# A change to a kernel

A Trainium2 kernel in raw Bass. Each change is traced through the code before it is run; then its result is given, and at the end why.

## The inputs

From the reference program:

~~~python
D_MODEL = 1024
BATCH = 1
SEQ = 256
DEPTH = 2
HEAD_DIM = 64
N_MOBA_HEADS = D_MODEL // (2 * HEAD_DIM)
N_DSA_HEADS = D_MODEL // (2 * HEAD_DIM)
MOBA_WIDTH = N_MOBA_HEADS * HEAD_DIM
DSA_WIDTH = N_DSA_HEADS * HEAD_DIM
MIX_WIDTH = MOBA_WIDTH + DSA_WIDTH
ROPE_THETA = 500000.0
ROPE_DIM = HEAD_DIM // 4
MOBA_BLOCK = 256
MOBA_TOPK = 3
MOBA_Q_CHUNK = 32
N_IDX_HEADS = 8
IDX_DIM = 64
DSA_TOPK = 256
DSA_Q_CHUNK = 64
D_FF = 2816
CONV_WIDTH = 3
NORM_EPS = 1e-6
N_MOD = 6
PROJ_WIDTH = 3 * MOBA_WIDTH + 3 * DSA_WIDTH + N_IDX_HEADS * IDX_DIM + IDX_DIM + N_IDX_HEADS
D_MIX = D_MODEL
S5_WIDTH = D_MIX // 2
S5_GROUP_CH = 16
S5_GROUPS = S5_WIDTH // S5_GROUP_CH
S5_STATE = 64
S5_CHUNK = 128
GLA_WIDTH = D_MIX - S5_WIDTH
GLA_HEADS = 4
GLA_DK = GLA_WIDTH // 2
GLA_HEAD_K = GLA_DK // GLA_HEADS
GLA_HEAD_V = GLA_WIDTH // GLA_HEADS
GLA_GATE_RANK = 16
GLA_GATE_TAU = 16.0
GLA_CHUNK = 64
IN_COLS = S5_WIDTH + 2 * GLA_DK + 2 * GLA_WIDTH + GLA_GATE_RANK
N_EXPERTS = 8
def setup_inputs(seed=0):
    out = dict(first_inputs(seed))
    for name, value in second_inputs(seed + 1).items():
        if name != "x":
            out[name + "_2"] = value
    return out
def setup_inputs(seed=0):
    import zlib
    import numpy as np
    out = dict(_drawn_inputs(seed))
    spreads = {}
    factors = {'g_post_mix': 3.225,
     'g_pre_ffn': 2.961,
     'b_conv': 3.409,
     'g_post_ffn': 4.053,
     'mod_b_2': 3.206,
     's5_lam_re_2': 64.0,
     's5_lam_im_2': 33.832,
     's5_log_dt_2': 35.912,
     's5_b_re_2': 35.408,
     's5_b_im_2': 54.616,
     's5_c_re_2': 43.696,
     's5_c_im_2': 38.544,
     's5_b_glu_2': 64.0,
     'gla_b_alpha_2': 8.0,
     'gla_head_gain_2': 5.808,
     'ln_mix_b_2': 2.721,
     'moe_b_router_2': 5.621,
     'ln_ffn_b_2': 2.839}
    for name, (base, spread) in spreads.items():
        noise = np.random.default_rng([zlib.crc32(name.encode()), seed]).standard_normal(out[name].shape)
        drawn = base * np.exp(spread * noise) if base else spread * noise
        out[name] = jnp.asarray(drawn.astype(out[name].dtype))
    for name, factor in factors.items():
        out[name] = (out[name] * factor).astype(out[name].dtype)
    return out
~~~

## The kernel

This version passes the check below. Parts that the changes do not touch are left out, as marked.

~~~python
import math
import numpy as np
import concourse.bass as bass
from concourse import mybir
F32 = mybir.dt.float32
F32R = mybir.dt.float32r
U8 = mybir.dt.uint8
ALU = mybir.AluOpType
ACT = mybir.ActivationFunctionType
AX = mybir.AxisListType
P = 128
D = 1024
S = 256
NT = S // P
KD = D // P
# ... lines 16 to 20 left out
TOPK = S // 4
# ... lines 22 to 24 left out
NE = 8
CW = 256
# ... lines 27 to 33 left out
SLOT = KD * CW
NEG = -1e30
LOWEST = -3e38
TSPAN = 32
# ... lines 38 to 43 stand in the diff
MW = 2 * CW
GROUPS = FF[3] // MW
# ... lines 46 to 55 left out
STEP = {what: j for j, what in enumerate(TURN)}
# ... lines 57 to 69 left out
LN_FFN = 88
def s5_rotated(l, u):
    return ("s5_h_dve" if u in DVE_UNITS else "s5_h", l, u)
def unit_heads(t, n):
    return [4 * (n // 2) + n % 2, 4 * (n // 2) + n % 2 + 2] if t else [n, n + 2, n + 4, n + 6]
# ... lines 75 to 79 left out
    key = np.arange(S)
    query = p[:, None] + P * np.arange(NT)[None, :]
    causal = np.where(key[None, None, :] <= query[:, :, None], 0.0, NEG).astype(np.float32)
    levels = np.zeros((P, len(LEVELS), P), np.float32)
    for n, half in enumerate(LEVELS):
# ... lines 85 to 105 left out
        self.count, self.at, self.owner = {}, {}, {}
    def of(self, engine):
        return Done(self, engine)
    def until(self, *event):
        return self.sems[event[0]], self.known[event]
# ... lines 111 to 116 left out
        self.signals, self.engine, self.last = signals, engine, None
    def begin(self):
        self.before = dict(self.signals.count)
# ... lines 120 to 126 left out
        s.at[event] = s.count[name]
        self.last = (s.sems[name], s.count[name])
# ... lines 129 to 135 left out
        s.at[event] = s.count[name]
# ... lines 137 to 147 left out
    return ("pe_tile", "up", l, 0, 2 * g + 1) if key[4] else ("pe_used", "up", l, g)
# ... lines 149 to 199 left out
def program(nc, A, out, sems, known):
    sig = Signals(sems, known)
    until, within = sig.until, sig.within
    sb = lambda name, cols, dt=F32: nc.alloc_sbuf_tensor(name, [P, cols], dt)[:, :]
    parts = {}
    def sb_split(name, cols):
        t = sb(name, cols)
        parts[name] = nc.alloc_sbuf_tensor_at(name + "_part", [P, cols], F32R, offset=nc.sbuf_base - 4 * cols)
        return t
    def split(ap):
        return bass.AP(parts[ap.tensor.name], ap.offset, ap.ap)
    def whole(ap):
        return split(ap).bitcast(F32)
# ... lines 213 to 216 left out
    hT = sb_split("hT", KD * S).rearrange("p (k s) -> p k s", k=KD)
    ring = sb_split("ring", SLOTS * SLOT)
    mod_gate = sb("mod_gate", 3 * D).rearrange("p (m d) -> p m d", m=3)
    mod_col = sb("mod_col", 2 * 48).rearrange("p (b c) -> p b c", b=2)
    fused = sb("fused", 2 * KD).rearrange("p (b c) -> p b c", b=2)
    scale_col = sb("scale_col", 2 * KD).rearrange("p (b c) -> p b c", b=2)
    mod_acc = sb("mod_acc", CW)
    gate_pick = sb("gate_pick", 4 * P).rearrange("p (b c) -> p b c", b=4)
# ... lines 225 to 232 stand in the diff
    sin = sb("sin_sb", NT * 8).rearrange("p (t f) -> p t f", t=NT)
    levels = sb("levels_sb", len(LEVELS) * P, U8).rearrange("p (n i) -> p n i", n=len(LEVELS))
    parity = sb("parity_sb", P)
    before = sb("before_sb", NE * NE).rearrange("p (a b) -> p a b", a=NE)
    ones = sb("ones", P)
    prow = sb_split("prow", 6 * P).rearrange("p (n c) -> p n c", n=6)
# ... lines 239 to 242 left out
    s5p = sb("s5p", 2 * 5 * 16).rearrange("p (l v j) -> p l v j", l=2, v=5)
    s5t = sb("s5t", 12 * 16).rearrange("p (v j) -> p v j", v=12)
# ... lines 245 to 252 left out
    class Carve:
        def __init__(self, at=0):
            self.at = at
        def __call__(self, pattern, **sizes):
            n = math.prod(sizes.values())
            v = region[:, self.at:self.at + n]
            self.at += n
            assert self.at <= REGION, self.at
            names = " ".join(sizes)
            return v.rearrange(f"p ({names}) -> p {names}", **dict(list(sizes.items())[:-1])) if len(sizes) > 1 else v
    c1 = Carve()
    proj = c1("", t=NT, n=PROJ1)
    qk = c1("", b=4, c=4, s=S)
    kiT = c1("", s=S)
    kidup = c1("", t=NT, n=P)
    idx_r = c1("", b=2, s=512)
# ... lines 269 to 283 stand in the diff
    uT = c2("", c=4, s=S)
    gqT = c2("", c=2, s=S)
# ... lines 286 to 304 left out
    w_hi = [low("", n=SLOT), low("", n=SLOT), high("", n=SLOT), high("", n=SLOT)]
    hf_hi = [prow.rearrange("p n c -> p (n c)")[:, i * S:(i + 1) * S] for i in range(2)] + [low("", s=S), low("", s=S)]
    assert low.at <= work_at and high.at <= REGION
    hT_hi = xn.rearrange("p t d -> p (t d)").rearrange("p (k s) -> p k s", k=KD)
# ... lines 309 to 330 left out
    place = cm("", t=NT, n=TURNS + 1)
    weight = cm("", t=NT, n=TURNS + 1)
# ... lines 333 to 338 stand in the diff
    def slot(key):
        i = where[key] % SLOTS
        return ring[:, i * SLOT:(i + 1) * SLOT]
    def loaded(key, r=None):
        i = where[key]
        n = 16 * (i // SLOTS + 1)
        return sems[f"slot_loaded{i % SLOTS}"], n if r is None else r * (16 * CHUNKS // SLOTS) + n
# ... lines 346 to 354 left out
    def source(key, turn=None):
# ... lines 356 to 383 left out
    def chunk(key):
        _, k, n = source(key)
        return slot(key)[:, 0:k * n].rearrange("p (k n) -> p k n", k=k)
    def hi_part(key):
# ... lines 388 to 393 stand in the diff
        return moe_hi[where[key] % SLOTS].rearrange("p (k n) -> p k n", k=k), chunk(key)
# ... lines 395 to 406 left out
    with nc.Block() as block:
        @block.tensor
        def _(pe):
# ... lines 410 to 413 left out
            def bank(key, freed, among=None):
                among = among or usable[0]
                b = among[turn[0] % len(among)]
                turn[0] += 1
                if user[b]:
                    pe.wait_ge(*until(*user[b]))
                user[b] = freed
                bank_of[key] = b
                return psum[b]
# ... lines 423 to 426 left out
                m.then_inc(*done("pe_tile", *key))
# ... lines 428 to 446 left out
                m.then_inc(*done("pe_tile", "columns", l, part))
# ... lines 448 to 452 left out
                m.then_inc(*done("pe_tile", "gate", l, h))
# ... lines 454 to 473 left out
                            m.then_inc(*done("pe_tile", "norm", l, stage, b))
# ... lines 475 to 481 left out
            def first_projections(l):
# ... lines 483 to 491 left out
                        m.then_inc(*done("pe_tile", "norm_t", l, t, b))
                def hT_half(t):
                    pe.wait_ge(*until("hT", l, "t", t, 2))
                    pe.wait_ge(*until("hTd", l, "t", t, 3))
                def half(i, t):
                    n, o = first[i]
                    key = ("in", l, n)
                    pe.wait_ge(*loaded(key))
# ... lines 500 to 504 left out
                        m.then_inc(*done("pe_tile", *key))
# ... lines 506 to 513 left out
            def in_tokens(l, n, among=None):
                key = ("in", l, n)
                pe.wait_ge(*loaded(key))
                w = chunk(key)
                nn = w.shape[2]
                o = bank(key, ("in_out", l, n), among).rearrange("p (t n) -> p t n", t=NT)
                for t in range(NT):
                    for k in range(KD):
# ... lines 522 to 527 stand in the diff
                w = chunk(key)
                nn = w.shape[2]
                o = bank(key, ("in_out", l, n), among).rearrange("p (t n) -> p t n", t=NT)
# ... lines 531 to 535 left out
                m.then_inc(*done("pe_tile", *key))
            def qk_tiles(l, b, c0, evac, among=None):
                for i in range(2):
                    transposes(("qk", l, b, evac, i), ("qk_out", l, evac, i),
                               [(j * S + t * P, proj[:, t, c0 + (2 * i + j) * P:c0 + (2 * i + j + 1) * P])
                                for j in range(2) for t in range(NT)], among)
            def indexer(l):
                pe.wait_ge(*until("rope", l, 2))
# ... lines 544 to 560 stand in the diff
                    pe.wait_ge(*until("c_second"))
                ada_bank(l + 1, "mix", ADA_BANK)
                for u in range(len(UNITS1) + 2):
                    if u < len(UNITS1):
                        g, t, n = UNITS1[u]
                        kn = (t + 1) * P
# ... lines 567 to 578 left out
                        m.then_inc(*done("pe_tile", "sc", l, u))
# ... lines 580 to 609 left out
                        m.then_inc(*done("pe_tile", "pv", l, u - 2))
# ... lines 611 to 636 left out
            def product(o, a_hi, a_lo, b_hi, b_lo, start, stop):
                nc.tensor.matmul(o, split(a_hi), split(b_hi), start=start, stop=False, skip_group_check=True)
                nc.tensor.matmul(o, split(a_lo), split(b_hi), start=False, stop=False, skip_group_check=True)
                return nc.tensor.matmul(o, split(a_hi), split(b_lo), start=False, stop=stop, skip_group_check=True)
# ... lines 641 to 658 left out
                                last.then_inc(*done("pe_tile", "up", l, 0, 2 * g + i))
# ... lines 660 to 716 left out
                norm_tiles(l, "mix", b_turned)
# ... lines 718 to 730 left out
                    m.then_inc(*done("pe_tile", "lg", l))
# ... lines 732 to 740 left out
                                    m.then_inc(*done("pe_tile", "bu", l, u, r))
# ... lines 742 to 763 left out
                                    m.then_inc(*done("pe_tile", "s5o", l, u))
# ... lines 765 to 796 left out
                    m.then_inc(*done("pe_tile", "glu", l, b))
# ... lines 798 to 809 left out
                            m.then_inc(*done("pe_tile", "off", l, par))
# ... lines 811 to 823 left out
                                    m.then_inc(*done("pe_tile", "lv", l, n, par))
# ... lines 825 to 834 left out
                    m.then_inc(*done("pe_tile", "go", l, t))
# ... lines 836 to 916 left out
                m.then_inc(*done("pe_tile", "places"))
# ... lines 918 to 934 left out
                             start=True, stop=True).then_inc(*done("pe_tile", "cT"))
# ... lines 936 to 944 left out
            norm_tiles(0, "mix")
# ... lines 946 to 948 left out
            for l in range(LAYERS):
                if l < 2:
                    if l == 0:
                        hT_ready(l, "mix")
                        ada_bank(0, 1, 7)
# ... lines 954 to 968 stand in the diff
                    usable[0] = range(8)
# ... lines 970 to 992 left out
                    m.then_inc(*done("pe_tile", "router"))
# ... lines 994 to 997 left out
        def _(sp):
            sp.dma_start(ident, A["const_ident"]).then_inc(*sig_sp.dma("ident_loaded"))
            sp.dma_start(crow[0:KD, :], A["c"][0].rearrange("(k p) -> k p", p=P)).then_inc(*sig_sp.dma("c_rows", 0))
# ... lines 1001 to 1089 left out
                    pool.wait_ge(*until("pe_tile", "s5o", l, u - 2))
# ... lines 1091 to 1116 left out
                    pool.wait_ge(*(until("pe_tile", "norm", nl, nstage, 3) if t else until("norm_turned", nl, nstage)))
# ... lines 1118 to 1155 left out
        def _(act):
            done = sig_act
            def tile(*key):
                act.wait_ge(*until("pe_tile", *key))
                return psum[bank_of[key]]
            def run(out_, in_, func, *event, **kw):
                return nc.scalar.activation(out_, in_, func, **kw).then_inc(*done(*event))
# ... lines 1163 to 1186 left out
                        act.wait_ge(*until("pe_tile", "norm_t", l, t, b))
# ... lines 1188 to 1193 left out
            def norm_split(l):
# ... lines 1195 to 1198 left out
                for b in (0, 2):
                    p_ = tile("norm", l, "ffn", b)
                    for i in range(2):
                        k = 2 * b + i
                        run(hT[:, k, :], p_[:, i * S:(i + 1) * S], ACT.Identity, "hT_half", l, "ffn", b, i,
                            scale=scale[:, k:k + 1], bias=shift[:, k:k + 1])
                    act.wait_ge(*done.prev())
                    high_part(b)
                    act.wait_ge(*until("hTd", l, "ffn", b + 1))
                    high_part(b + 1)
            def in_out(l, n):
# ... lines 1210 to 1212 left out
            def post_squares(l, stage, t):
                act.wait_ge(*until(*y_ready(l, stage, t)))
                act.wait_ge(*done.prev())
                for c in range(2):
                    i = 2 * t + c
                    if c:
# ... lines 1219 to 1238 stand in the diff
                    norm_halves(l)
                else:
                    norm_out(l, "mix")
                if l == 0:
# ... lines 1243 to 1251 stand in the diff
                            p_ = tile("qk", l, 0, "qi", j)
# ... lines 1253 to 1267 stand in the diff
                        run(qk[:, b, 2 * j:2 * j + 2, :].rearrange("p c s -> p (c s)"), p_, ACT.Copy, "qk_out", l, name, j,
                            scale=0.125 if b == 1 else 1.0)
                for u, (g, t, n) in enumerate(UNITS1):
                    if g == 1 and (t, n) == (0, 0):
                        for b, name in ((0, "dq"), (3, "dk")):
                            for j in range(2):
                                p_ = tile("qk", l, b, name, j)
                                run(qk[:, b, 2 * j:2 * j + 2, :].rearrange("p c s -> p (c s)"), p_, ACT.Copy, "qk_out", l, name, j,
                                    scale=0.125 if b == 0 else 1.0)
                    act.wait_ge(*until("att_max", l, u))
                    if u >= 2:
                        act.wait_ge(*until("pe_tile", "pT", l, u - 2))
                    kn = (t + 1) * P
                    heads = unit_heads(t, n)
# ... lines 1282 to 1409 left out
                act.wait_ge(*until("pe_tile", "router"))
# ... lines 1411 to 1448 left out
            def ffn(l):
                groups = ffn_groups(l)
                for g in range(groups):
# ... lines 1452 to 1456 left out
                    for f in (2 * g, 2 * g + 1):
                        p_ = tile("up", l, 0, f)
                        if l < 2:
                            if g:
                                act.wait_ge(*until("up_act", l, 0, f - 2))
                            run(ffn_tmp[:, f % 2, :], p_[:, 0:S], ACT.Identity, "tap", l, f,
                                scale=col(l, "w_conv", 1, 44 + f), bias=col(l, "b_conv", 1, f))
# ... lines 1464 to 1466 left out
                        if l < 2:
                            run(ffn_tmp[:, 2 + f % 2, :], ffn_tmp[:, f % 2, :], ACT.Gelu_apprx_tanh, "up_act", l, 0, f)
                        else:
                            run(ffn_tmp[:, 2 + f % 2, :], p_[:, 0:S], ACT.Silu, "up_act", l, 0, f)
# ... lines 1471 to 1476 stand in the diff
            run(c_act.rearrange("p b k -> p (b k)"), p_[:, 0:2 * KD], ACT.Silu, "c_raw")
            act.wait_ge(*until("prow_zero"))
            n_rows = 0
            for l in range(LAYERS):
                if l == 2:
                    for i, name in enumerate(("ln_ffn_g_2", "ln_ffn_b_2")):
                        at = LN_FFN + 8 * i
                        act.dma_start(prow[at:at + 8, 1, :], A[name][0].rearrange("(r p) -> r p", p=P)).then_inc(*done.dma("param_dma", l, name, 0))
                for name, r in (PROW if l < 2 else PROW2).items():
# ... lines 1486 to 1496 left out
                    at = 0
                    while at < n:
# ... lines 1499 to 1502 left out
                        act.dma_start(dst, src[at:at + take]).then_inc(*done.dma("param_dma", l, name, at))
# ... lines 1504 to 1546 left out
        def _(dve):
            done = sig_dve
            v = nc.vector
            def tile(*key):
                dve.wait_ge(*until("pe_tile", *key))
                return psum[bank_of[key]]
            def after():
                dve.wait_ge(*done.prev())
            chain = [0]
            def link():
                chain[0] += 1
                return done("dve_chain", chain[0])
# ... lines 1559 to 1572 left out
                    dve.wait_ge(*until("pe_tile", "gate", l, h - 2))
# ... lines 1574 to 1606 left out
                v.tensor_tensor(split(chunk(key)), chunk(key), whole(hi_part(key)), ALU.subtract).then_inc(*done("w_lo", *key))
# ... lines 1608 to 1622 left out
            def norm_halves(l):
                scale, shift = modulation(l, "mix")
                for t in range(NT):
                    if t:
                        scaled(l, "mix", t)
                    for b in (1, 3):
                        dve.wait_ge(*until("pe_tile", "norm_t", l, t, b))
                        p_ = psum[bank_of["norm", l, "mix", b]]
                        for i in range(2):
                            k = 2 * b + i
                            v.tensor_scalar(hT[:, k, t * P:(t + 1) * P], p_[:, i * S + t * P:i * S + t * P + P],
                                            scale[:, k:k + 1], shift[:, k:k + 1], ALU.mult, ALU.add)\
                                .then_inc(*(done("hTd", l, "t", t, b) if i else link()))
            def norm_split(l):
                scale, shift = modulation(l, "ffn")
                def low_part(b):
                    dve.wait_ge(*until("hT_hi", l, b))
                    h = hT[:, 2 * b:2 * b + 2, :]
                    v.tensor_tensor(split(h), h, whole(hT_hi[:, 2 * b:2 * b + 2, :]), ALU.subtract).then_inc(*done("hT_lo", l, b))
                for b in (1, 3):
                    p_ = tile("norm", l, "ffn", b)
                    for i in range(2):
                        k = 2 * b + i
                        v.tensor_scalar(hT[:, k, :], p_[:, i * S:(i + 1) * S], scale[:, k:k + 1], shift[:, k:k + 1], ALU.mult, ALU.add)\
                            .then_inc(*(done("hTd", l, "ffn", b) if i else link()))
                    low_part(b - 1)
                    low_part(b)
            def rope(l, c0, heads, *event):
                a = proj[:, :, c0:c0 + heads * HD].rearrange("p t (h d) -> p t h d", d=HD)
                x1, x2 = a[:, :, :, 0:8], a[:, :, :, 8:16]
                for t in range(NT):
# ... lines 1654 to 1656 left out
                    ta, tb, tc, td = (rope_t[:, i, t, 0:heads, :] for i in range(4))
# ... lines 1658 to 1660 left out
                    v.tensor_tensor(td, y1, s, ALU.mult).then_inc(*link())
# ... lines 1662 to 1696 stand in the diff
                    v.tensor_scalar(dsa_mask[:, t, 0:kn], idx_work[:, t, 0:kn], -2e38, NEG, ALU.is_gt, ALU.mult).then_inc(*link())
                    after()
                    v.tensor_tensor(dsa_mask[:, t, 0:kn], dsa_mask[:, t, 0:kn], causal[:, t, 0:kn], ALU.min).then_inc(*link())
            def attention(l):
                n_units = len(UNITS1)
                for u in range(n_units + 2):
                    if u < n_units:
                        g, t, n = UNITS1[u]
                        kn, nh = (t + 1) * P, 2 if t else 4
# ... lines 1706 to 1712 left out
                        v.tensor_reduce(att_nm[:, u, 0:nh], s, AX.X, ALU.max, negate=True).then_inc(*done("att_max", l, u))
# ... lines 1714 to 1722 left out
                    if 1 <= u <= n_units:
                        p_ = tile("pT", l, u - 1)
                        if u >= 3:
                            dve.wait_ge(*until("pe_tile", "pv", l, u - 3))
                        v.tensor_copy(att_pT[:, (u - 1) % 2, :], p_).then_inc(*done("att_pT", l, u - 1))
# ... lines 1728 to 1730 left out
                            dve.wait_ge(*until("pe_tile", "pv", l, u - 2))
# ... lines 1732 to 1922 left out
            def ffn(l):
                def low_down(g):
                    key = ("down", l, 0, g)
                    dve.wait_ge(*until("w_hi", *key))
                    v.tensor_tensor(split(chunk(key)), chunk(key), whole(hi_part(key)), ALU.subtract).then_inc(*done("w_lo_down", l, g))
                groups = ffn_groups(l)
                for g in range(groups):
# ... lines 1930 to 1934 left out
                    for f in (2 * g, 2 * g + 1):
# ... lines 1936 to 1947 left out
                        v.tensor_tensor(hf[:, f % 4, :], ffn_tmp[:, 2 + f % 2, :], p_[:, S:2 * S], ALU.mult).then_inc(*link())
                        after()
                        v.tensor_copy(split(hf_hi[f % 4]), hf[:, f % 4, :]).then_inc(*link())
                        after()
# ... lines 1952 to 1957 stand in the diff
                        pick_gate(l + 1, 1)
# ... lines 1959 to 1962 left out
                    if 7 <= g < 11:
# ... lines 1964 to 1970 stand in the diff
                def ts(o, i, a, b, f, g=None):
                    after()
                    (v.tensor_scalar(o, i, a, b, f, g) if g is not None else v.tensor_scalar(o, i, a, b, f)).then_inc(*link())
# ... lines 1974 to 2029 stand in the diff
                for r in range(2):
                    b = Bnat[:, r].rearrange("p (c j) n -> p c (j n)", c=4)
                    v.tensor_tensor(b, b, mask, ALU.mult).then_inc(*(done("b_masked", l) if r else link()))
            def s5(l):
# ... lines 2034 to 2037 left out
                def c_parts():
                    fr, fi = (s5p[:, l - 2, i, :].unsqueeze(2).broadcast_to([P, 16, 32]) for i in (3, 4))
                    cr, ci, o0, o1, tmp = (a.rearrange("p c (j n) -> p (c j) n", n=32) for a in
                                           (Cmask[:, 0], Cmask[:, 1], Cst[:, 0], Cst[:, 1], Cnat[:, 0]))
                    after()
                    v.tensor_tensor(o0, cr, fr, ALU.mult).then_inc(*link())
                    v.tensor_tensor(tmp, ci, fi, ALU.mult).then_inc(*link())
                    after()
                    v.tensor_tensor(o0, o0, tmp, ALU.subtract).then_inc(*link())
                    after()
                    v.tensor_tensor(o1, cr, fi, ALU.mult).then_inc(*link())
                    v.tensor_tensor(tmp, ci, fr, ALU.mult).then_inc(*link())
                    after()
                    v.scalar_tensor_tensor(o1, o1, -1.0, tmp, ALU.mult, ALU.subtract).then_inc(*done("cst", l))
# ... lines 2052 to 2058 left out
                def gate_sums():
                    dve.wait_ge(*until("gla_ln", l))
                    v.scalar_tensor_tensor(gz[:, 0], gb, 0.0, gz[:, 1], ALU.min, ALU.subtract).then_inc(*link())
# ... lines 2062 to 2068 left out
                    dve.wait_ge(*until("pe_tile", "s5o", l, 4 * qq + 3))
# ... lines 2070 to 2100 left out
                        dve.wait_ge(*until("pe_tile", "s5o", l, u - 2))
# ... lines 2102 to 2135 left out
                        dve.wait_ge(*until("pe_tile", "off", l, 1) if m == 2 else until("pe_tile", "lv", l, m - 3, 1))
# ... lines 2137 to 2173 left out
            def route():
# ... lines 2175 to 2200 left out
                v.tensor_reduce(moe[:, 2, :, 0], cb, AX.X, ALU.add).then_inc(*link())
                after()
                v.reciprocal(moe[:, 3, :, 0], moe[:, 2, :, 0]).then_inc(*link())
# ... lines 2204 to 2223 left out
            for l in range(LAYERS):
                if l == 1:
                    norm_halves(l)
# ... lines 2227 to 2241 stand in the diff
                            after()
                            for h in range(2):
                                v.tensor_copy(kidup[:, :, HD * h:HD * h + HD], proj[:, :, KI:KI + HD])\
                                    .then_inc(*(done("kidup", l) if h else link()))
# ... lines 2246 to 2256 stand in the diff
                        pick_gate(0, 1)
                    after()
# ... lines 2259 to 2304 left out
    for last in (False, True):
# ... lines 2306 to 2316 left out
~~~

## The check

Each version is built for the chip and then run in the instruction-level simulator with its race detector on. The run must end, and the outputs must be finite and agree with the reference within bounds. A version can fail by a data race, a semaphore race, a deadlock, NaN or inf, wrong values, a read of memory that it has not written, or a refusal by the build. The simulator fills memory that was never written with NaN and refuses most reads of bytes that still belong to an earlier tile.

## Change 1, to the kernel above

~~~diff
--- before.py
+++ after.py
@@ -38,6 +38,8 @@
 QI, KI, WI = 3072, 3584, 3648
 ALPHA = float(np.float32((2.0 * 2) ** 0.25))
 PROJ_ORDER = [12, 13, 14, 0, 1, 2, 3, 6, 7, 8, 9, 4, 5, 10, 11]
+IN_WHOLE = 3
+IDX_PAIRS = [((0, 0), (0, 1)), ((1, 0), (1, 1)), ((1, 2), (1, 3))]
 LEVELS = [64, 32, 16, 8, 4, 2, 1, 0]
 DVE_UNITS = (7,)
 S5_CHUNKS = [(8, 1), (2, 3), (4, 5), (6, 7)]
@@ -225,8 +227,9 @@
     ada_rows = sb("ada_rows_sb", ADA)
     c_wide = sb("c_wide", KD * (AT + 32)).rearrange("p (k c) -> p k c", k=KD)
     rows = sb("rows", 2 * D).rearrange("p (m d) -> p m d", m=2)
-    hf = sb_split("hf", 4 * S).rearrange("p (b s) -> p b s", b=4)
-    ffn_tmp = sb("ffn_tmp", 4 * S).rearrange("p (b s) -> p b s", b=4)
+    ffn_rows = sb_split("ffn_rows", 8 * S)
+    hf = ffn_rows[:, 0:4 * S].rearrange("p (b s) -> p b s", b=4)
+    ffn_tmp = ffn_rows[:, 4 * S:8 * S].rearrange("p (b s) -> p b s", b=4)
     ident = sb("ident_sb", P)
     causal = sb("causal_sb", NT * S).rearrange("p (t s) -> p t s", t=NT)
     cos = sb("cos_sb", NT * 8).rearrange("p (t f) -> p t f", t=NT)
@@ -269,15 +272,18 @@
     idx_acc = c1("", t=NT, s=S)
     idx_work = c1("", t=NT, s=S)
     dsa_mask = c1("", t=NT, s=S)
-    att_s = c1("", b=2, s=512)
-    att_p = c1("", b=2, s=512)
-    att_pT = c1("", b=2, s=512)
     rope_t = c1("", v=4, t=NT, h=16, f=8)
     top8 = c1("", t=NT, n=8)
     w_idx = c1("", t=NT, n=8)
     att_nm = c1("", u=12, h=4)
     att_rs = c1("", g=2, t=NT, h=NH)
     att_ri = c1("", g=2, t=NT, h=NH)
+    in_at = c1.at
+    att_s = c1("", b=2, s=512)
+    att_p = c1("", b=2, s=512)
+    att_pT = c1("", b=2, s=512)
+    ci = Carve(in_at)
+    in_hi = [ci("", n=SLOT), ci("", n=SLOT), ffn_rows]
     c2 = Carve()
     eC = c2("", j=16, s=S)
     eS = c2("", j=16, s=S)
@@ -333,6 +339,7 @@
     moe_hi = [cm("", n=SLOT) for _ in range(SLOTS - 1)] + [hT.rearrange("p k s -> p (k s)")]
     turns = nc.alloc_sbuf_tensor("turns", [P, TURNS], mybir.dt.int32)[:, :]
     junk = ffn_tmp.rearrange("p b s -> p (b s)")
+    level_rows = idx_r.rearrange("p b s -> p (b s)")
     psum = [nc.alloc_psum_tensor(f"bank{i}", [P, 512], F32)[:, :] for i in range(8)]
     bank_of = {}
     sig_pe, sig_act, sig_dve, sig_pool, sig_sp = (sig.of(e) for e in ("pe", "act", "dve", "pool", "sp"))
@@ -388,6 +395,9 @@
         _, k, n = source(key)
         i = ffn_chunks(key[1]).index(key)
         return w_hi[i % len(w_hi)].rearrange("p (k n) -> p k n", k=k)
+    def in_part(l, n):
+        key = ("in", l, n)
+        return in_hi[(PROJ_ORDER.index(n) - IN_WHOLE) % len(in_hi)].rearrange("p (k n) -> p k n", k=KD), chunk(key)
     def moe_parts(e, j):
         key = ("moe", 3, e, j)
         _, k, n = source(key)
@@ -522,6 +532,19 @@
                         m = nc.tensor.matmul(o[:, t, 0:nn], hT[:, k, t * P:(t + 1) * P], w[:, k, :],
                                              start=k == 0, stop=k == KD - 1)
                 m.then_inc(*done("pe_tile", *key))
+            def in_tokens_split(l, n):
+                key = ("in", l, n)
+                if n == PROJ_ORDER[IN_WHOLE]:
+                    for b in range(4):
+                        pe.wait_ge(*until("hT_lo", l, "in", b))
+                pe.wait_ge(*until("w_lo", "in", l, n))
+                wh, w = in_part(l, n)
+                o = bank(key, ("in_out", l, n)).rearrange("p (t n) -> p t n", t=NT)
+                for t in range(NT):
+                    ts = slice(t * P, (t + 1) * P)
+                    for k in range(KD):
+                        m = product(o[:, t, :], hT_hi[:, k, ts], hT[:, k, ts], wh[:, k, :], w[:, k, :], k == 0, k == KD - 1)
+                m.then_inc(*done("pe_tile", *key))
             def in_features(l, n, among):
                 key = ("in", l, n)
                 pe.wait_ge(*loaded(key))
@@ -544,17 +567,19 @@
                 qk_tiles(l, 0, QI, "qi")
                 pe.wait_ge(*until("kidup", l))
                 transposes(("kiT", l), ("kiT_out", l), [(t * P, kidup[:, t, :]) for t in range(NT)])
-            def indexer_logits(l):
+            def indexer_logits(l, part):
+                pair = IDX_PAIRS[part]
                 pe.wait_ge(*until("kiT_out", l))
-                for t in range(NT):
-                    for n in range(4 if t else 2):
-                        o = bank(("idx", l, t, n), ("idx_relu", l, t, n))
-                        kn = (t + 1) * P
-                        for i, h in enumerate(unit_heads(t, n)):
-                            r = 64 * (h % 2)
-                            m = nc.tensor.matmul(o[:, i * kn:(i + 1) * kn], qk[r:r + 64, 0, h // 2, t * P:(t + 1) * P],
-                                                 kiT[r:r + 64, 0:kn], start=True, stop=True)
-                        m.then_inc(*done("pe_tile", "idx", l, t, n))
+                outs = [bank(("idx", l, t, n), ("idx_relu", l, t, n)) for t, n in pair]
+                heads = [unit_heads(t, n) for t, n in pair]
+                for i in range(len(heads[0])):
+                    for (t, n), o, hs in zip(pair, outs, heads):
+                        h, kn = hs[i], (t + 1) * P
+                        r = 64 * (h % 2)
+                        m = nc.tensor.matmul(o[:, i * kn:(i + 1) * kn], qk[r:r + 64, 0, h // 2, t * P:(t + 1) * P],
+                                             kiT[r:r + 64, 0:kn], start=True, stop=True)
+                        if i == len(hs) - 1:
+                            m.then_inc(*done("pe_tile", "idx", l, t, n))
             def attention(l):
                 o = {}
                 if l:
@@ -954,15 +979,17 @@
                     else:
                         first_projections(l)
                     for i, n in enumerate(PROJ_ORDER):
-                        if l == 0 or i >= 2:
+                        if i >= IN_WHOLE:
+                            in_tokens_split(l, n)
+                        elif l == 0 or i >= 2:
                             in_tokens(l, n)
                         if l == 0:
                             for q in ([8 + i] if i < 14 else [22, 23]):
                                 ada_sum(0, 1, q, 8)
                         if i == 4:
                             indexer(l)
-                        if i == 6:
-                            indexer_logits(l)
+                        if 6 <= i < 9:
+                            indexer_logits(l, i - 6)
                     pe.wait_ge(*until("rope", l, 0))
                     qk_tiles(l, 1, 0, "mq")
                     qk_tiles(l, 2, 512, "mk")
@@ -1219,20 +1246,27 @@
                         act.wait_ge(*until("y_gated", l, stage, t, 1))
                     run(junk[:, c * 512:(c + 1) * 512], psum[bank_of["y", l, stage, i]], ACT.Square, "y_ssq", l, stage, i,
                         accum_out=stat[:, 8 + i:9 + i])
-            def s5_params():
+            def s5_steps():
                 for l in (2, 3):
                     act.wait_ge(*done.prev())
                     run(s5t[:, l - 2, :], col(l, "s5_log_dt_2", 16), ACT.Exp, "s5_dt", l)
-                for l in (2, 3):
-                    act.wait_ge(*until("s5_angle", l))
-                    run(s5p[:, l - 2, 0, :], s5t[:, 2, :], ACT.Exp, "s5_exp", l)
-                    run(s5p[:, l - 2, 2, :], s5t[:, 4, :], ACT.Sin, "act_chain", l, "s5sin")
-                    run(s5t[:, 5, :], s5t[:, 4, :], ACT.Sin, "s5_sin", l, scale=0.5)
+            def s5_angles(l):
+                act.wait_ge(*until("s5_angle", l))
+                run(s5p[:, l - 2, 0, :], s5t[:, 2, :], ACT.Exp, "s5_exp", l)
+                run(s5p[:, l - 2, 2, :], s5t[:, 4, :], ACT.Sin, "act_chain", l, "s5sin")
+                run(s5t[:, 5, :], s5t[:, 4, :], ACT.Sin, "s5_sin", l, scale=0.5)
+            def in_leading(l, i):
+                n = PROJ_ORDER[i]
+                act.wait_ge(*loaded(("in", l, n)))
+                if i >= IN_WHOLE + len(in_hi):
+                    act.wait_ge(*until("pe_tile", "in", l, PROJ_ORDER[i - len(in_hi)]))
+                hi, w = in_part(l, n)
+                run(split(hi), w, ACT.Copy, "w_hi", "in", l, n)
             def later_constants():
                 act.wait_ge(*until("ssq", 0, "mix", 1))
                 for name, t_ in (("rope_cos", cos.rearrange("p t f -> p (t f)")), ("rope_sin", sin.rearrange("p t f -> p (t f)")),
                                  ("causal", causal.rearrange("p t s -> p (t s)")), ("parity", parity),
-                                 ("levels", junk), ("before", before.rearrange("p a b -> p (a b)"))):
+                                 ("levels", level_rows), ("before", before.rearrange("p a b -> p (a b)"))):
                     act.dma_start(t_, A["const_" + name]).then_inc(*done.dma("const_dma", name))
             def mixer_one(l):
                 if l:
@@ -1243,9 +1277,13 @@
                     later_constants()
                     load_gate_bias(0)
                 load_rows(l, "mix")
-                if l == 1:
-                    s5_params()
+                act.wait_ge(*(until("hTd", 1, "t", 1, 3) if l else until("hTd", 0, "mix", 3)))
+                act.wait_ge(*(until("hT", 1, "t", 1, 2) if l else until("hT", 0, "mix", 2)))
+                for b in range(4):
+                    run(split(hT_hi[:, 2 * b:2 * b + 2, :]), hT[:, 2 * b:2 * b + 2, :], ACT.Copy, "hT_hi", l, "in", b)
                 for i, n in enumerate(PROJ_ORDER):
+                    if IN_WHOLE <= i + 2 < len(PROJ_ORDER):
+                        in_leading(l, i + 2)
                     in_out(l, n)
                     if i == 4:
                         for j in range(2):
@@ -1253,15 +1291,13 @@
                             run(qk[:, 0, 2 * j:2 * j + 2, :].rearrange("p c s -> p (c s)"), p_, ACT.Copy, "qk_out", l, "qi", j)
                         p_ = tile("kiT", l)
                         run(kiT, p_[:, 0:S], ACT.Copy, "kiT_out", l)
-                    if i == 6:
-                        for t in range(NT):
-                            for n2 in range(4 if t else 2):
-                                p_ = tile("idx", l, t, n2)
-                                m = n2 if t else n2
-                                order = n2 + (2 if t else 0)
-                                if order >= 2:
-                                    act.wait_ge(*until("idx_sum", l, order - 2))
-                                run(idx_r[:, order % 2, :], p_, ACT.Relu, "idx_relu", l, t, n2, scale=0.125)
+                    if 6 <= i < 9:
+                        for t, n2 in IDX_PAIRS[i - 6]:
+                            p_ = tile("idx", l, t, n2)
+                            order = n2 + (2 if t else 0)
+                            if order >= 2:
+                                act.wait_ge(*until("idx_sum", l, order - 2))
+                            run(idx_r[:, order % 2, :], p_, ACT.Relu, "idx_relu", l, t, n2, scale=0.125)
                 for b, name in ((1, "mq"), (2, "mk")):
                     for j in range(2):
                         p_ = tile("qk", l, b, name, j)
@@ -1471,6 +1507,10 @@
                     if g + 1 < groups:
                         leading(("down", l, 0, g))
                     next_loads(l, g)
+                    if l == 0 and g == 0:
+                        s5_steps()
+                    if l == 0 and g in (2, 5):
+                        s5_angles(2 + g // 3)
             act.dma_start(x, A["x"][0].rearrange("(t p) d -> p t d", p=P)).then_inc(*done.dma("x_loaded"))
             act.dma_start(ada_rows, A["const_ada_rows"]).then_inc(*done.dma("ada_rows_loaded"))
             p_ = tile("cT")
@@ -1662,35 +1702,37 @@
                     after()
                     v.tensor_tensor(y1, ta, tb, ALU.subtract).then_inc(*link())
                     v.tensor_tensor(y2, tc, td, ALU.add).then_inc(*(done(*event) if t else link()))
-            def indexer_sum(l):
-                order = 0
-                for t in range(NT):
+            def in_low(l, n):
+                dve.wait_ge(*until("w_hi", "in", l, n))
+                hi, w = in_part(l, n)
+                v.tensor_tensor(split(w), w, whole(hi), ALU.subtract).then_inc(*done("w_lo", "in", l, n))
+            def indexer_sum(l, part):
+                for t, n in IDX_PAIRS[part]:
+                    order = n + (2 if t else 0)
                     kn = (t + 1) * P
                     acc = idx_acc[:, t, 0:kn]
-                    first = True
-                    for n in range(4 if t else 2):
-                        dve.wait_ge(*until("idx_relu", l, t, n))
-                        heads = unit_heads(t, n)
-                        for i, h in enumerate(heads):
-                            r = idx_r[:, order % 2, i * kn:(i + 1) * kn]
-                            last = i == len(heads) - 1
-                            ev = done("idx_sum", l, order) if last else link()
-                            if first:
-                                v.tensor_scalar(acc, r, w_idx[:, t, h:h + 1], None, ALU.mult).then_inc(*ev)
-                            else:
-                                v.scalar_tensor_tensor(acc, r, w_idx[:, t, h:h + 1], acc, ALU.mult, ALU.add).then_inc(*ev)
-                            after()
-                            first = False
-                        order += 1
+                    dve.wait_ge(*until("idx_relu", l, t, n))
+                    heads = unit_heads(t, n)
+                    for i, h in enumerate(heads):
+                        r = idx_r[:, order % 2, i * kn:(i + 1) * kn]
+                        ev = done("idx_sum", l, order) if i == len(heads) - 1 else link()
+                        after()
+                        if (n, i) == (0, 0):
+                            v.tensor_scalar(acc, r, w_idx[:, t, h:h + 1], None, ALU.mult).then_inc(*ev)
+                        else:
+                            v.scalar_tensor_tensor(acc, r, w_idx[:, t, h:h + 1], acc, ALU.mult, ALU.add).then_inc(*ev)
+                if part != 1:
+                    after()
                     v.tensor_tensor(idx_work[:, t, 0:kn], acc, causal[:, t, 0:kn], ALU.add).then_inc(*link())
-            def top_keys(l):
-                for r in range(TOPK // 8):
+            def top_keys(l, rounds):
+                for r in rounds:
                     for t in range(NT):
                         kn = (t + 1) * P
                         after()
                         v.max(top8[:, t, :], idx_work[:, t, 0:kn]).then_inc(*link())
                         after()
                         v.match_replace(idx_work[:, t, 0:kn], top8[:, t, :], idx_work[:, t, 0:kn], LOWEST).then_inc(*link())
+            def key_mask(l):
                 for t in range(NT):
                     kn = (t + 1) * P
                     after()
@@ -1952,6 +1994,10 @@
                         v.tensor_tensor(split(hf[:, f % 4, :]), hf[:, f % 4, :], whole(hf_hi[f % 4]), ALU.subtract).then_inc(*done("up_out", l, 0, f))
                     if g + 1 < groups:
                         low_down(g)
+                    if l == 0 and 1 <= g <= 7 and g != 5:
+                        half = {1: (2, 0), 3: (2, 1), 4: (3, 0), 7: (3, 1)}
+                        if g in half:
+                            s5_params(*half[g])
                     if g == 5:
                         acc_out(l + 1, "rest", ADA - 1)
                         pick_gate(l + 1, 0)
@@ -1964,7 +2010,7 @@
                         gate_out(l + 1, g - 7)
                         if g < 9:
                             pick_gate(l + 1, g - 5)
-            def s5_params(l):
+            def s5_params(l, half):
                 dt, lre, lim = s5t[:, l - 2, :], col(l, "s5_lam_re_2", 16), col(l, "s5_lam_im_2", 16)
                 X, Y, TH, SH, T, U, FR, FI, M = (s5t[:, i, :] for i in (2, 3, 4, 5, 6, 7, 8, 9, 10))
                 R, CO, SI, fr, fi = (s5p[:, l - 2, i, :] for i in range(5))
@@ -1974,56 +2020,58 @@
                 def tt(o, a, b, f):
                     after()
                     v.tensor_tensor(o, a, b, f).then_inc(*link())
-                dve.wait_ge(*until("s5_dt", l))
-                if l == 3:
-                    dve.wait_ge(*until("s5_sin", 2))
-                v.tensor_tensor(X, lre, dt, ALU.mult).then_inc(*link())
-                tt(Y, lim, dt, ALU.mult)
-                ts(T, Y, 1.0 / (2 * math.pi), 12582912.0, ALU.mult, ALU.add)
-                ts(T, T, 12582912.0, None, ALU.subtract)
-                c1_, c2_ = 6.28125, float(np.float32(2 * math.pi - 6.28125))
-                c3_ = float(2 * math.pi - 6.28125 - c2_)
-                after()
-                v.scalar_tensor_tensor(TH, T, -c1_, Y, ALU.mult, ALU.add).then_inc(*link())
-                after()
-                v.scalar_tensor_tensor(TH, T, -c2_, TH, ALU.mult, ALU.add).then_inc(*link())
-                after()
-                v.scalar_tensor_tensor(TH, T, -c3_, TH, ALU.mult, ALU.add).then_inc(*link())
-                pi = 3.1415925
-                after()
-                v.tensor_scalar(TH, TH, pi, -pi, ALU.min, ALU.max).then_inc(*done("s5_angle", l))
-                ts(U, X, -0.5, 0.5, ALU.max, ALU.min)
-                ts(T, U, 1.0 / 9, 1.0, ALU.mult, ALU.add)
-                for n in range(8, 1, -1):
+                if half == 0:
+                    dve.wait_ge(*until("s5_dt", l))
+                    if l == 3:
+                        dve.wait_ge(*until("s5_sin", 2))
+                    v.tensor_tensor(X, lre, dt, ALU.mult).then_inc(*link())
+                    tt(Y, lim, dt, ALU.mult)
+                    ts(T, Y, 1.0 / (2 * math.pi), 12582912.0, ALU.mult, ALU.add)
+                    ts(T, T, 12582912.0, None, ALU.subtract)
+                    c1_, c2_ = 6.28125, float(np.float32(2 * math.pi - 6.28125))
+                    c3_ = float(2 * math.pi - 6.28125 - c2_)
+                    after()
+                    v.scalar_tensor_tensor(TH, T, -c1_, Y, ALU.mult, ALU.add).then_inc(*link())
+                    after()
+                    v.scalar_tensor_tensor(TH, T, -c2_, TH, ALU.mult, ALU.add).then_inc(*link())
+                    after()
+                    v.scalar_tensor_tensor(TH, T, -c3_, TH, ALU.mult, ALU.add).then_inc(*link())
+                    pi = 3.1415925
+                    after()
+                    v.tensor_scalar(TH, TH, pi, -pi, ALU.min, ALU.max).then_inc(*done("s5_angle", l))
+                    ts(U, X, -0.5, 0.5, ALU.max, ALU.min)
+                    ts(T, U, 1.0 / 9, 1.0, ALU.mult, ALU.add)
+                    for n in range(8, 1, -1):
+                        tt(T, T, U, ALU.mult)
+                        ts(T, T, 1.0 / n, 1.0, ALU.mult, ALU.add)
                     tt(T, T, U, ALU.mult)
-                    ts(T, T, 1.0 / n, 1.0, ALU.mult, ALU.add)
-                tt(T, T, U, ALU.mult)
-                dve.wait_ge(*until("s5_sin", l))
-                tt(M, X, U, ALU.is_equal)
-                ts(U, R, -1.0, None, ALU.add)
-                tt(T, T, U, ALU.subtract)
-                tt(T, T, M, ALU.mult)
-                tt(T, T, U, ALU.add)
-                tt(SH, SH, SH, ALU.mult)
-                ts(SH, SH, -2.0, None, ALU.mult)
-                ts(CO, SH, 1.0, None, ALU.add)
-                tt(FR, T, CO, ALU.mult)
-                tt(FR, FR, SH, ALU.add)
-                tt(FI, R, SI, ALU.mult)
-                tt(T, lre, lre, ALU.mult)
-                tt(U, lim, lim, ALU.mult)
-                tt(T, T, U, ALU.add)
-                after()
-                v.reciprocal(M, T).then_inc(*link())
-                tt(fr, FR, lre, ALU.mult)
-                tt(T, FI, lim, ALU.mult)
-                tt(fr, fr, T, ALU.add)
-                tt(fr, fr, M, ALU.mult)
-                tt(fi, FI, lre, ALU.mult)
-                tt(T, FR, lim, ALU.mult)
-                tt(fi, fi, T, ALU.subtract)
-                after()
-                v.tensor_tensor(fi, fi, M, ALU.mult).then_inc(*(done("s5_params") if l == 3 else link()))
+                else:
+                    dve.wait_ge(*until("s5_sin", l))
+                    tt(M, X, U, ALU.is_equal)
+                    ts(U, R, -1.0, None, ALU.add)
+                    tt(T, T, U, ALU.subtract)
+                    tt(T, T, M, ALU.mult)
+                    tt(T, T, U, ALU.add)
+                    tt(SH, SH, SH, ALU.mult)
+                    ts(SH, SH, -2.0, None, ALU.mult)
+                    ts(CO, SH, 1.0, None, ALU.add)
+                    tt(FR, T, CO, ALU.mult)
+                    tt(FR, FR, SH, ALU.add)
+                    tt(FI, R, SI, ALU.mult)
+                    tt(T, lre, lre, ALU.mult)
+                    tt(U, lim, lim, ALU.mult)
+                    tt(T, T, U, ALU.add)
+                    after()
+                    v.reciprocal(M, T).then_inc(*link())
+                    tt(fr, FR, lre, ALU.mult)
+                    tt(T, FI, lim, ALU.mult)
+                    tt(fr, fr, T, ALU.add)
+                    tt(fr, fr, M, ALU.mult)
+                    tt(fi, FI, lre, ALU.mult)
+                    tt(T, FR, lim, ALU.mult)
+                    tt(fi, fi, T, ALU.subtract)
+                    after()
+                    v.tensor_tensor(fi, fi, M, ALU.mult).then_inc(*(done("s5_params") if l == 3 else link()))
             def b_mask(l):
                 dve.wait_ge(*until(f"s5_load{l}", 1, 1, 1))
                 mask = parity.unsqueeze(1).broadcast_to([P, 4, P])
@@ -2227,15 +2275,21 @@
                 else:
                     norm(l, "mix")
                 if l == 1:
-                    s5_params(2)
-                    s5_params(3)
                     v.tensor_copy(c_wide[:, :, AT], c_act[:, 1, :]).then_inc(*done("c_second"))
                 if l < 2:
                     for i, n in enumerate(PROJ_ORDER):
+                        if i == IN_WHOLE - 1:
+                            dve.wait_ge(*until("pe_tile", "in", l, n))
+                            for b in range(4):
+                                dve.wait_ge(*until("hT_hi", l, "in", b))
+                                h = hT[:, 2 * b:2 * b + 2, :]
+                                v.tensor_tensor(split(h), h, whole(hT_hi[:, 2 * b:2 * b + 2, :]), ALU.subtract).then_inc(*done("hT_lo", l, "in", b))
+                        if IN_WHOLE <= i + 2 < len(PROJ_ORDER):
+                            in_low(l, PROJ_ORDER[i + 2])
                         if i == 2:
                             if l == 0:
                                 dve.wait_ge(*until("const_dma", "before"))
-                                v.tensor_copy(levels.rearrange("p n i -> p (n i)"), junk).then_inc(*link())
+                                v.tensor_copy(levels.rearrange("p n i -> p (n i)"), level_rows).then_inc(*link())
                             dve.wait_ge(*until("in_out", l, 14))
                             v.tensor_scalar(w_idx, proj[:, :, WI:WI + 8], float(np.float32(8 ** -0.5)), None, ALU.mult).then_inc(*link())
                             rope(l, QI, 9, "rope", l, 2)
@@ -2246,11 +2300,14 @@
                         if i == 6:
                             dve.wait_ge(*until("in_out", l, 3))
                             rope(l, 0, 16, "rope", l, 0)
-                            indexer_sum(l)
+                        if 6 <= i < 9:
+                            indexer_sum(l, i - 6)
                         if i == 10:
                             dve.wait_ge(*until("in_out", l, 9))
                             rope(l, 1536, 16, "rope", l, 1)
-                            top_keys(l)
+                        if 9 <= i < 13:
+                            top_keys(l, (2 * (i - 9), 2 * (i - 9) + 1))
+                    key_mask(l)
                     if l == 0:
                         acc_out(0, 1, ADA - 1)
                         pick_gate(0, 0)
~~~

### Trace

1. The diff, hunk by hunk.
- Constants `IN_WHOLE = 3` and `IDX_PAIRS`.
- `hf` and `ffn_tmp` become halves of one split tensor `ffn_rows` (8*256 = 2048 columns).
- `att_s`, `att_p` and `att_pT` move to the end of `c1`. `in_hi` holds two 2048-column carves from `in_at`, plus `ffn_rows`.
- `level_rows` aliases `idx_r`; `in_part` picks one of three `in_hi` buffers.
- PE: `in_tokens_split`; `indexer_logits` by pairs at i = 6, 7, 8.
- ACT: `hT_hi` copies, `in_leading`, relus by pairs, `s5_steps` and `s5_angles` moved into ffn, and the levels DMA to `level_rows`.
- DVE: `in_low`, `hT_lo`, `indexer_sum` by part, `top_keys` in pieces, `key_mask`, `s5_params` by halves in ffn.

2. Shapes. SLOT = 8*256 = 2048, and `ffn_rows` has 8*256 = 2048 columns, so it holds one chunk. Chunk 14 starts at 3584 and PROJ_WIDTH is 3656, so it has 72 columns. It stands at index 2 and stays whole, so every split chunk has 256 columns and `o[:, t, :]` matches. `in_hi` reaches in_at + 4096, against 3072 for the att buffers. REGION is not shown and `assert self.at <= REGION` guards it, so that total cannot be formed.

3. Is the three-buffer `in_hi` reused safely? ACT leads by two: i = 1 fills index 3 (buffer 0), i = 2 index 4 (buffer 1), i = 3 index 5 (buffer 2), i = 4 index 6 (buffer 0). The guard `if i >= IN_WHOLE + len(in_hi)` gives a wait on `until("pe_tile", "in", l, PROJ_ORDER[i - len(in_hi)])`, so index 6 waits for index 3. The last, index 14 at i = 12, waits for index 11. The printed guard covers the reuse.

4. Is `hT` overwritten while matmuls read it whole? DVE at i = 2 waits `until("pe_tile", "in", l, n)` for chunk 14. The Trainium skill's TensorE page says matmuls complete in program order, so chunks 12 and 13 are also done. Each subtraction then waits for its `hT_hi`. PE waits for all four `hT_lo` before index 3, and `w_lo` follows `w_hi`. The order holds.

5. Does the lead form a cycle? DVE at i = 2 calls `in_low` for index 4, which needs `w_hi` made by ACT at i = 2 before `in_out(l, 14)`. PE's chunk 14 needs no `w_lo`. At i = 6 ACT leads index 8 after PE's index 5, whose `w_lo` DVE made at i = 3. At i = 12 index 14 follows index 11, whose `w_lo` DVE made at i = 9. None of these waits points forward.

6. PE pairs. (0,0) has heads 0, 2, 4, 6 on rows 0-63 and (0,1) has heads 1, 3, 5, 7 on rows 64-127. Two `bank` calls in succession give different banks, so the two row tiles of a pair never share one. Each head writes its own columns, 4*128 or 2*256 = 512. Each tile increments after its last head. ACT orders 2 to 5 wait for `idx_sum` of order - 2, so `idx_r` alternates properly provided that DVE signals.

7. Levels: `level_rows` and `levels` both have 1024 elements. DVE reads it at i = 2 after `const_dma`. ACT's first relu into it follows `kiT_out`, hence `kidup`, which DVE issues after that copy. The new alias is ordered.

8. Does the rewritten `indexer_sum` wait on the right value? The old loop made `ev`, issued the instruction with `.then_inc(*ev)`, and called `after()` afterwards. The new loop reads:
`ev = done("idx_sum", l, order) if i == len(heads) - 1 else link()`
`after()`
and only then issues `v.tensor_scalar(acc, ...).then_inc(*ev)`.
`link()` returns `done("dve_chain", chain[0])`, and `done` is the engine's `Done` object. Its printed body records `s.at[event] = s.count[name]` and sets `self.last = (s.sems[name], s.count[name])`. `after()` is `dve.wait_ge(*done.prev())`.

9. What value does that wait have? The body of `prev` is left out. The one state printed for the previous signal is `self.last`, set when `done` is called, and other callers call `after()` before evaluating `link()`, as in `ts`: `after()` first, `.then_inc(*link())` after it. With n for the DVE count after `rope(l, 0, 16, ...)`, the first trip of part 0 (t = 0, n = 0, i = 0) calls `link()`, making the count n + 1 and `self.last` the pair (semaphore, n + 1). `after()` then asks for n + 1. The only instruction that brings n + 1 is the `tensor_scalar` behind that wait on the same queue.

10. Could something else bring the value? `sig_dve` belongs to DVE, and its compute events are raised by instructions in DVE program order. The count n + 1 was reserved for this one instruction, and no later DVE instruction can start past the wait. The two passes of `for last in (False, True)` do not move a wait behind its own increment. The same order recurs at i = 1, 2, 3 and in parts 1 and 2, but the first trip of layer 0 already stops.

11. Consequences: `idx_sum` 0 and 1 never arrive. ACT blocks at i = 7 on `until("idx_sum", l, 0)` after its first two relus. DVE never makes `w_lo` for index 9 (due at i = 7), so PE blocks at index 9.

12. Remaining places. `top_keys` gets rounds (0,1), (2,3), (4,5), (6,7), which is eight, equal to TOPK // 8 = 8. The part-1 skip of the `idx_work` add is right, since t = 1 finishes in part 2. S5: ACT at g = 2 waits for the angle of DVE g = 1; DVE g = 3 and g = 4 follow ACT g = 2; ACT g = 5 follows DVE g = 4; DVE g = 7 closes. No cycle there.

13. Weighing: buffers, banks and the weight lead hold in the printed lines. The self-wait in `indexer_sum` is met on every schedule in layer 0 at i = 6, before any output exists. The forecast is a deadlock. The residual doubt is the unprinted body of `prev`.

Verdict before the run: it deadlocks (chance of passing: 4 in 100).

### Result

The version deadlocked.

~~~text
DeadlockException: Deadlock detected!
simulate(): machine quiescent with 22 timeline(s) still parked — deadlock:
  core 0 I-10265: parked on SemWait { wait: SyncWait { sync_type: semaphore, id: 102, ant_name: Some("pe_tile"), wait_mode: sem_ge_imm, wait_value: Some(27), wait_reg: None }, receive_overhead_ns: 0 }
  core 0 I-11143: parked on SemWait { wait: SyncWait { sync_type: semaphore, id: 191, ant_name: Some("variance"), wait_mode: sem_ge_imm, wait_value: Some(3), wait_reg: None }, receive_overhead_ns: 35 }
  core 0 I-11763: parked on SemWait { wait: SyncWait { sync_type: semaphore, id: 215, ant_name: Some("idx_sum"), wait_mode: sem_ge_imm, wait_value: Some(1), wait_reg: None }, receive_overhead_ns: 8 }
[cut]
~~~

## Trying a fix

Steps 8 to 11 found this fault. The printed `idx_sum` wait for 1 fits ACT's `until("idx_sum", l, 0)`; the `dve_chain` self-wait is not among the printed lines, and the message is cut. One repair is to take `done.prev()` before `ev` is made.

~~~diff
--- before.py
+++ after.py
@@ -1716,6 +1716,6 @@
                     for i, h in enumerate(heads):
                         r = idx_r[:, order % 2, i * kn:(i + 1) * kn]
+                        after()
                         ev = done("idx_sum", l, order) if i == len(heads) - 1 else link()
-                        after()
                         if (n, i) == (0, 0):
                             v.tensor_scalar(acc, r, w_idx[:, t, h:h + 1], None, ALU.mult).then_inc(*ev)
~~~

Each trip now waits for the event before its own, so the accumulator chain stays ordered and `idx_sum` reaches ACT. No count changes. The main risk is a fault hidden behind the first stop: after `in_low`, `after()` names `w_lo`, so older writes of `idx_acc` and `idx_work` rest on DVE completion order. The `in_hi` and `hT_hi` aliases and the S5 parts in `ffn` have also not run yet. The printed waits speak for a pass. Chance of passing: 85 in 100.

The patched version passed the check.

The run confirms that the patched version ends with correct values; it was not run on a chip. The swap cures the fault, gives up no overlap and keeps the whole change. No other printed line has the slip. The forecast says of the `in_hi` and `hT_hi` aliases that they "have also not run yet"; in layer 0 they were already in use from i = 1 and before, ahead of the stop at i = 6.

## Why change 1 failed

The deciding rule comes from the code: a wait must not need an increment issued behind it on its own engine. Before the change `after()` stood below the instruction that carried `ev`, so it named a signal already issued. The Trainium skill's PSUM page calls the VectorE queue strict FIFO, so a chip would hang too (not run).

The trace in hindsight. The forecast was right, and by the real cause. Step 9 decided it, and it holds. It rested on the left-out body of `prev`; the deadlock and the pass of the patched version, which only swaps the two lines, settle that doubt. Step 11's "ACT blocks at i = 7" fits the message. Its "PE blocks at index 9" is not settled: at i = 8 the matmul queue also asks for banks, and how many of the eight are usable there is left out, and the three printed waits name no engine. REGION in step 2 was not printed; the patched version keeps those carves, so they fit.

To carry over. When a loop is rewritten and a helper both reserves a semaphore value and records it as the latest, check that the latest value is read for the wait before the value of the instruction that the wait guards is reserved.
